# A change to a kernel

A Trainium2 kernel in raw Bass. Each change is traced through the code before it is run; then its result is given, and at the end why.

## The inputs

From the reference program:

~~~python
D_MODEL = 1024
BATCH = 1
SEQ = 1024
DEPTH = 1
DEC_BATCH = 8
DEC_SEQ = 1
PAST_LEN = 1024
PAGE_SIZE = 128
HEAD_DIM = 64
H_FOX = 6
H_SB = 6
FOX_W = H_FOX * HEAD_DIM
SB_W = H_SB * HEAD_DIM
D_LRU = D_MODEL - FOX_W - SB_W
LRU_BLOCKS = 4
LRU_BW = D_LRU // LRU_BLOCKS
LRU_C = 8.0
LRU_CONV = 4
D_FF = 2816
FFN_CONV = 3
Q_BLOCK = 128
DN_ALPHA = (2 * DEPTH) ** 0.25
DN_BETA = (8 * DEPTH) ** -0.25
LN_EPS = 1e-5
FGATE_BIAS = 3.0
IN_SIZES = (FOX_W, FOX_W, FOX_W, H_FOX, SB_W, SB_W, SB_W, D_LRU, D_LRU)
IN_SCALES = (1.0, 1.0, DN_BETA, 1.0, 1.0, 1.0, DN_BETA, 1.0, 1.0)
IN_SPLITS = tuple(int(v) for v in np.cumsum(IN_SIZES)[:-1])
kernel_name = "hybrid_fox_sb_rglru_step"
~~~

The reference program's inputs, by name, type and shape:

~~~text
x_prompt: float32 [1, 1024, 1024]
x_sample: float32 [8, 1, 1024]
cache_fox_k: float32 [1, 80, 128, 6, 64]
cache_fox_v: float32 [1, 80, 128, 6, 64]
cache_fox_logf: float32 [1, 80, 128, 6]
cache_sb_k: float32 [1, 80, 128, 6, 64]
cache_sb_v: float32 [1, 80, 128, 6, 64]
state_lru_h: float32 [1, 8, 256]
state_lru_conv: float32 [1, 8, 3, 256]
state_ffn_conv: float32 [1, 8, 2, 2816]
page_table: int32 [8, 8]
c_prompt: float32 [1, 1024]
c_sample: float32 [8, 1024]
w_ada: float32 [1, 1024, 6144]
b_ada: float32 [1, 6144]
w_in: float32 [1, 1024, 2822]
b_fgate: float32 [1, 6]
w_lru_conv: float32 [1, 4, 256]
b_lru_conv: float32 [1, 256]
w_rgate: float32 [1, 4, 64, 64]
b_rgate: float32 [1, 256]
w_igate: float32 [1, 4, 64, 64]
b_igate: float32 [1, 256]
lru_lambda: float32 [1, 256]
w_out: float32 [1, 1024, 1024]
ln1_g: float32 [1, 1024]
ln1_b: float32 [1, 1024]
w_up: float32 [1, 1024, 5632]
w_ffn_conv: float32 [1, 3, 2816]
b_ffn_conv: float32 [1, 2816]
w_down: float32 [1, 2816, 1024]
ln2_g: float32 [1, 1024]
ln2_b: float32 [1, 1024]
~~~

## The kernel

This version passes the check below. Parts that the changes do not touch are left out, as marked.

~~~python
import concourse.bass as bass
from concourse import mybir
from concourse.alu_op_type import AluOpType as ALU
from contextlib import ExitStack
F32 = mybir.dt.float32
F32R = mybir.dt.float32r
I32 = mybir.dt.int32
BF16 = mybir.dt.bfloat16
ACT = mybir.ActivationFunctionType
AX = mybir.AxisListType
ds = bass.ds
P = 128
def hybrid_step(nc, i, o):
    SEQ, D = i["x_prompt"].shape[1:]
    NB = i["x_sample"].shape[0]
    TOK = SEQ + NB
    NCH = 3
    CH = TOK // NCH
    KT = D // P
# ... lines 20 to 27 left out
    FT = DFF // P
# ... lines 29 to 38 left out
    with ExitStack() as ctx:
# ... lines 40 to 55 left out
        acts_raw = stR.enter_context(nc.sbuf_tensor("acts_raw", [P, KT, TOK], F32))
# ... lines 57 to 64 left out
        w_raw = sb("w_raw", [P, 4, KT, P])
# ... lines 66 to 195 left out
        HT = 2 * QC
        HK = KT // 2
# ... lines 198 to 203 left out
        u_a = sb9("u_a", [P, TOK])
        u_c = sb9("u_c", [P, TOK])
        u_p = sb9("u_p", [P, HT])
        u_b = sb9("u_b", [P, HT])
# ... lines 208 to 211 left out
        t_raw = st9.enter_context(nc.sbuf_tensor("t_raw", [P, 3, HK, HT], F32))
        g_raw = st9.enter_context(nc.sbuf_tensor("g_raw", [P, 2, 2, TOK], F32))
        st9.close()
        t4_raw = acts_raw[:, 0:HK, HT:TOK]
# ... lines 216 to 305 left out
        t_s = sem("t_s")
# ... lines 307 to 312 left out
        s_sum = sem("s_sum")
        w_c = sem("w_c")
        w_s = sem("w_s")
        u_pm = sem("u_pm")
        d_pm = sem("d_pm")
        d_ev = sem("d_ev")
        a_sn = sem("a_sn")
        v_c = sem("v_c")
        v_g = sem("v_g")
        u_d = sem("u_d")
        u_k = sem("u_k")
        u_g_ = sem("u_g_")
        u_h = sem("u_h")
        u_l = sem("u_l")
        y_b = sem("y_b")
        y_t = sem("y_t")
# ... lines 329 to 416 left out
        at = PRE
# ... lines 418 to 436 left out
        order = [("k", 0)]
# ... lines 438 to 453 left out
        AFTER = {16: "bias", 18: "kf", 19: "peak", 21: "level", 24: "own", 26: "vf", SB_Z + 2: "tail",
                 LATE + 8: "ks", LATE + 11: "vs", X1_AT + 9: "lru"}
# ... lines 456 to 468 left out
        at = PRE
# ... lines 470 to 513 left out
        PRE_Y = 3
# ... lines 515 to 519 left out
        def q4(ap):
            return ap.rearrange("p (j n) -> p j n", n=QC)
        def chunk_cols(j):
            return slice(j * QC, j * QC + QP)
        def tile_cols(tt):
            at = tt * P // QP * QC + tt * P % QP
            return slice(at, at + P)
# ... lines 527 to 538 left out
            return KT // 2 * (n // KT) + n % (KT // 2), n // (KT // 2) % 2
        A0_BANK = {3: 0, 0: 1, 2: 2, 1: 3}
        B0_BANK = {0: 4, 3: 5, 2: 6, 1: 7}
        P0_AT = {(0, 3): 1, (0, 0): 2, (0, 2): 3, (1, 0): 4, (1, 3): 5, (1, 2): 6}
        def acc(role, p):
# ... lines 544 to 553 stand in the diff
            for name in products(p) if p < FT else ("D0", "D1", "D2", "D3"):
                Q[p, name] = len(Q)
                if name[0] == "D":
                    n_d += 1
                    DONE[p, name] = 4 * n_d
                else:
                    n_u += 1
                    DONE[p, name] = 4 + n_u
        BY_Q = list(Q)
        def x_at(p, name):
            return BY_Q[Q[p, name] + 4] if Q[p, name] + 4 < len(BY_Q) else None
        def raw_of(p, name):
            at = 2 * (p % 2)
            if name[0] == "D" and p < FT:
                return w_raw[:, at + int(name[1]) % 2, 0:HK]
            if name[0] == "D":
                k, h = int(name[1]) // 2, int(name[1]) % 2
                return w_gated[:, k, 512 * h:512 * h + 512].rearrange("p (k n) -> p k n", n=P)
            return {"A11": w_raw[:, at, 0:HK], "A12": w_raw[:, at, HK:KT], "S4": w_raw[:, at, HK:KT], "A21": w_raw[:, at + 1, 0:HK],
                    "S2": s_blocks[:, 1], "S1": s_blocks[:, 0],
                    "S3": w_raw[:, at + 1, 0:HK], "A22": w_raw[:, at + 1, HK:KT]}[name]
# ... lines 575 to 581 stand in the diff
                n = int(name[1]) - 1
                return t_hi[:, n], t_lo[:, n]
            k, t = {"A11": (first, 0), "A12": (second, 0), "S4": (second, HT), "A22": (first, HT)}[name]
            return acts_hi[:, k, t:t + HT], acts_lo[:, k, t:t + HT]
        block = ctx.enter_context(nc.Block())
# ... lines 587 to 604 left out
        def _(sp):
# ... lines 606 to 618 left out
            sp.dma_start(x_rows[:, :, 0:D // 2], xv[:, :, 0:D // 2]).then_inc(s_x[0], 16)
# ... lines 620 to 622 left out
            for h in range(2):
                t = slice(h * TT // 2, (h + 1) * TT // 2)
                sp.dma_start(x_rows[:, t, D // 2:D], xv[:, t, D // 2:D]).then_inc(s_x[1 + h], 16)
# ... lines 626 to 650 left out
            def ring_free(n):
                if n < NRING:
                    sp.wait_ge(s_ko, 1)
                elif n - NRING < NKEYS:
# ... lines 655 to 701 left out
            def mix_load(t0, t1, half, done):
                cols = slice(SEQ // 2 * half, SEQ // 2 * half + SEQ // 2)
# ... lines 704 to 723 left out
                    sp.wait_ge(n_r, 6 * (n - 2) + 6)
                sp.dma_start(x_tile[:, n % 2], x_rows_d[:, tt]).then_inc(n_x[n % 2], 16)
            def pair_load(p):
                if p == 1:
                    sp.wait_ge(n_r, 6 * len(ORDER))
                elif p == 2:
                    sp.wait_ge(g_ws, KT + 4)
                else:
                    sp.wait_ge(w_s, Q[p - 2, "A22"] + 1)
                for j in range(2):
                    at = j * DFF + p * P
                    sp.dma_start(w_raw[:, 2 * (p % 2) + j], w_up[:, :, at:at + P]).then_inc(u_wl[p % 2], 16)
            def down_load(p):
# ... lines 737 to 745 stand in the diff
            pair_load(2)
            for p in range(2, FT, 2):
                pair_load(p + 1)
                down_load(p)
                if p + 2 < FT:
                    pair_load(p + 2)
            sp.wait_ge(w_s, Q[FT - 2, "A22"] + 1)
            for k in range(2):
                sp.dma_start(w_last[:, k], w_down[:, FT - 2 + k]).then_inc(y_wl, 16)
            sp.wait_ge(u_pm, DONE[FT - 1, "S3"])
            sp.dma_start(ln2g[:], i["ln2_g"].to_broadcast([P, D])).then_inc(y_b, 16)
            sp.dma_start(ln2b[:], i["ln2_b"].to_broadcast([P, D])).then_inc(y_b, 16)
# ... lines 758 to 768 left out
            for c in range(2):
                half = slice(512 * c, 512 * c + 512)
# ... lines 771 to 782 left out
        def _(pool):
# ... lines 784 to 807 left out
            nc.gpsimd.memset(f_rk[:].bitcast(F32), 1.0).then_inc(s_fz, 1)
            G = nc.gpsimd
            for n in range(LASTC * KT):
                cols = chunk_cols(CHUNK[n // KT])
# ... lines 812 to 823 stand in the diff
                G.tensor_tensor(s_blocks[:, 1], s_blocks[:, 0], a11, ALU.subtract).then_inc(s_sum, 1)
                G.tensor_tensor(a21, a11, a21, ALU.subtract).then_inc(s_sum, 1)
                pool.wait_ge(s_sum, s0 + 3)
                pool.wait_ge(w_s, Q[p, "A12"] + 1)
                G.tensor_tensor(a12, a12, s_blocks[:, 1], ALU.subtract).then_inc(s_sum, 1)
# ... lines 829 to 834 left out
        def _(dve):
# ... lines 836 to 846 left out
            nc.vector.tensor_reduce(sel[:], ident[:].rearrange("p (j c) -> p c j", c=32)[:, 0:NC], AX.X, ALU.add)
# ... lines 848 to 859 left out
            def split(n):
# ... lines 861 to 867 left out
                V.tensor_tensor(w_lo[:, slot, :, 0:cols], w_raw[:, slot, :, 0:cols], w_hi[:, slot, :, 0:cols].bitcast(F32),
                                ALU.subtract).then_inc(s_wlo, 1)
            def mod_pair(fh):
# ... lines 871 to 875 left out
                k = slice(KT + KT // 2 * fh, KT + KT // 2 * (fh + 1))
                nc.vector.tensor_scalar(modT[:, k], modT[:, k], 1.0, None, ALU.add).then_inc(s_one, 1)
            for fh in range(2):
                mod_pair(fh)
                for n in range(KT * fh, KT * fh + KT):
# ... lines 881 to 887 left out
                    nc.vector.tensor_tensor(acts_lo[:, f, h * 512:h * 512 + 512], h_full[:, n % 2],
                                            acts_hi[:, f, h * 512:h * 512 + 512].bitcast(F32), ALU.subtract).then_inc(s_hlo, 1)
# ... lines 890 to 897 left out
            nc.vector.tensor_tensor(acts_lo[:, :, SEQ:TOK], hs_full[:], acts_hi[:, :, SEQ:TOK].bitcast(F32), ALU.subtract).then_inc(s_hs, 1)
# ... lines 899 to 902 left out
            def reduce(r):
# ... lines 904 to 910 left out
                V.tensor_reduce(scores[:, kind, NPG // 2 * half:NPG // 2 * half + NPG // 2, b],
                                pages.rearrange("p a (h d) -> p a h d", d=HD), AX.X, ALU.add).then_inc(s_kd, 1)
# ... lines 913 to 920 left out
            def gates_sum():
# ... lines 922 to 931 left out
                step(V.tensor_tensor(fparts[:, 1].bitcast(F32R), fcum, fparts[:, 0], ALU.subtract))
# ... lines 933 to 1010 left out
            def set_up():
# ... lines 1012 to 1019 left out
                V.tensor_reduce(d_grp[:], ident[0:R48, 0:R48].rearrange("p (b h) -> p b h", h=H), AX.X, ALU.add)
                V.tensor_reduce(d_head[:], ident[:].rearrange("p (g c) -> p c g", c=32)[:, 0:H], AX.X, ALU.add)
# ... lines 1022 to 1030 left out
            def decode_step(g):
# ... lines 1032 to 1038 left out
                if g == 17:
# ... lines 1040 to 1043 left out
                    dstep(V.tensor_reduce(sums[:, 0], z_fox.rearrange("p k n -> p n k"), AX.X, ALU.max))
# ... lines 1045 to 1052 left out
                if g == 20:
                    dve.wait_ge(s_pm, JOB["peak"] + 1)
                    V.tensor_copy(d_small[:, 1:2], ps_dense[0:R48, P:P + 1])
                    emptied("peak", V.tensor_reduce(d_small[:, 0:1], ps_dense[0:R48, 0:P + 1], AX.X, ALU.max, negate=True))
# ... lines 1057 to 1087 left out
            def take_set(name):
# ... lines 1089 to 1095 left out
                acc, new = d_acc[:, kind, 0:cols], ps_dense[:, 0:cols]
                if n % NPG == 0:
                    emptied(name, V.tensor_copy(acc, new))
                else:
                    emptied(name, V.tensor_tensor(acc, acc, new, ALU.add))
# ... lines 1101 to 1110 left out
            def conv_step(t, ks):
                xr, xc = XR_BUF[t], XC_BUF[t]
                if ks[0] == 0:
# ... lines 1114 to 1116 left out
                for k in ks:
# ... lines 1118 to 1123 left out
                if ks[-1] == 2:
                    V.tensor_copy(lru_cols[:, t, 0:3], xr[:, SEQ - 3:SEQ])
                    rstep(V.tensor_copy(lru_cols[:, t, 4 + NB:4 + 2 * NB], xr[:, SEQ:TOK]))
                    RV["conv", t] = rd
            def lru_step(g):
# ... lines 1129 to 1159 left out
                for t in range(LT):
# ... lines 1161 to 1164 left out
                    if g == NU + 2:
                        rstep(V.tensor_copy(acts_hi[:, 2 * WT + t], x))
                        rstep(V.tensor_tensor(acts_lo[:, 2 * WT + t], x, acts_hi[:, 2 * WT + t].bitcast(F32), ALU.subtract))
            def mix_low(n):
                t, qb, c = UNITS[HALVES[n]]
                half = slice(qb // 4 * 512, qb // 4 * 512 + 512)
# ... lines 1171 to 1174 left out
                V.tensor_tensor(acts_lo[:, t, half] if last else mix_lo[:], mix_lo[:].bitcast(F32), hi, ALU.subtract).then_inc(v_l, 1)
            def split_into(m, slot, round_, hi, lo, nk=KT):
# ... lines 1177 to 1179 left out
                V.tensor_tensor(lo, w_raw[:, slot, 0:nk], hi.bitcast(F32), ALU.subtract).then_inc(g_ws, 1)
# ... lines 1181 to 1184 left out
            for g in range(NU + V_LAG):
# ... lines 1186 to 1205 left out
                if g == NU - 5:
# ... lines 1207 to 1211 left out
                    V.tensor_tensor(acts_lo[:, 0:2 * WT, SEQ:TOK], d_out[:], acts_hi[:, 0:2 * WT, SEQ:TOK].bitcast(F32), ALU.subtract).then_inc(o_l, 1)
# ... lines 1213 to 1223 left out
            k1 = slice(4 * KT, 5 * KT)
# ... lines 1225 to 1242 left out
            def h2_hi(c, fs=range(KT)):
                cols = chunk_cols(CHUNK[c])
                for f in fs:
# ... lines 1246 to 1248 left out
                    if c == LASTC:
                        dve.wait_ge(n_hi, n + 1)
                        V.tensor_tensor(acts_lo[:, f, cols], h2_full[:, n % 2, 0:QP], acts_hi[:, f, cols].bitcast(F32), ALU.subtract).then_inc(n_lo2, 1)
# ... lines 1252 to 1254 left out
            def norm_tile(n, tt):
# ... lines 1256 to 1274 left out
                V.tensor_scalar(dst, x, st[:, 12:13], st[:, 15:16], ALU.subtract, ALU.mult).then_inc(n_r, 1)
# ... lines 1276 to 1289 left out
            def sample_acts(js):
                cols = slice(QS * js.start, QS * js.stop)
# ... lines 1292 to 1297 left out
                V.tensor_tensor(lo, src, hi.bitcast(F32), ALU.subtract).then_inc(n_sa, 1)
            tv = 0
            def mix(out, in0, in1, op):
                nonlocal tv
                tv += 1
                V.tensor_tensor(out, in0, in1, op).then_inc(t_v, 1)
                dve.wait_ge(t_v, tv)
            b11, b21, b12, b22 = [(acts_hi[:, k, t:t + HT].bitcast(F32), acts_lo[:, k, t:t + HT].bitcast(F32))
                                  for t in (0, HT) for k in (slice(0, HK), slice(HK, KT))]
            t1, t2, t3 = [t_raw[:, n] for n in range(3)]
# ... lines 1308 to 1323 left out
            sample_acts(slice(1, NJ))
            h2_hi(2, range(2, 6))
            dve.wait_ge(o_pm, NJ * KT)
            sample_acts(slice(0, 1))
# ... lines 1328 to 1334 left out
            def sub(p, name):
                at = Q[p, name] % 4
                dve.wait_ge(w_c, Q[p, name] + 1)
                V.tensor_tensor(wq_lo[:, at], raw_of(p, name), wq_hi[:, at].bitcast(F32), ALU.subtract).then_inc(w_s, 1)
            def ahead(p, name):
                if x_at(p, name):
                    sub(*x_at(p, name))
            def t_sub(n, t):
                dve.wait_ge(t_c, n)
                V.tensor_tensor(t_lo[:, t], t_raw[:, t], t_hi[:, t].bitcast(F32), ALU.subtract).then_inc(t_s, 1)
# ... lines 1345 to 1352 stand in the diff
                    dve.wait_ge(u_l, p)
                ua, uc = q4(u_a[:]), q4(u_c[:])
                V.tensor_scalar(u_c[:], u_a[:], wc(2, p), vecT[:, A_BFC + p:A_BFC + p + 1], ALU.mult, ALU.add).then_inc(u_d, 1)
                dve.wait_ge(u_d, 3 * p + 1)
                for n in (1, 0):
                    d = 2 - n
                    V.scalar_tensor_tensor(out=uc[:, :, d:QP], in0=ua[:, :, 0:QP - d], scalar=wc(n, p), in1=uc[:, :, d:QP], op0=ALU.mult, op1=ALU.add)
                    V.scalar_tensor_tensor(out=uc[:, 1:NJ, 0:d], in0=ua[:, 0:NJ - 1, QP - d:QP], scalar=wc(n, p), in1=uc[:, 1:NJ, 0:d], op0=ALU.mult, op1=ALU.add)
                    V.scalar_tensor_tensor(out=uc[:, :, QP:QC], in0=sfc[:, :, :, n, p], scalar=wc(n, p), in1=uc[:, :, QP:QC],
                                           op0=ALU.mult, op1=ALU.add).then_inc(u_d, 1)
                    if n == 1:
                        dve.wait_ge(u_d, 3 * p + 2)
            def gate(p):
                uc = q4(u_c[:])
                dve.wait_ge(u_g_, p + 1)
                if p == 0:
# ... lines 1369 to 1378 stand in the diff
                if p >= FT - 2:
                    V.tensor_copy(g_smp[:, p % 2].rearrange("p (j n) -> p j n", n=QS), uc[:, :, QP:QC]).then_inc(y_gs, 1)
                V.tensor_copy(g_buf[:, p % 2, 0], u_c[:]).then_inc(u_h, 1)
                dve.wait_ge(u_h, p + 1)
                V.tensor_tensor(g_buf[:, p % 2, 1], u_c[:], g_buf[:, p % 2, 0].bitcast(F32), ALU.subtract).then_inc(u_l, 1)
            def first_half(p):
                dve.wait_ge(u_pm, DONE[p, "A12"])
                dve.wait_ge(a_sn, 3 * (p - 1) + 1)
                dve.wait_ge(u_k, p)
                dve.wait_ge(u_d, 3 * p)
                V.tensor_tensor(q4(u_a[:])[:, 0:2], q4(u_p[:]), acc("a", p), ALU.add).then_inc(v_c, 1)
            def second_half(p, name, role):
                dve.wait_ge(u_pm, DONE[p, name])
                dve.wait_ge(a_sn, 3 * (p - 1) + 2)
                if role == "d":
                    dve.wait_ge(v_c, VC(p, 2))
                V.tensor_tensor(q4(u_a[:])[:, 2:4], q4(u_a[:])[:, 2:4], acc(role, p), ALU.add).then_inc(v_c, 1)
            def other_half(p):
                dve.wait_ge(a_sn, 3 * (p - 1) + 3)
                V.tensor_tensor(q4(u_b[:]), q4(u_b[:]), acc("c", p), ALU.add).then_inc(v_c, 1)
            def gate_weights():
                dve.wait_ge(y_gr, 1)
                dve.wait_ge(y_wl, 32)
                for k in range(2):
                    V.tensor_tensor(w_gated[:, k], w_last[:, k], y2_bank(2).rearrange("p a n -> p (a n)"), ALU.mult).then_inc(y_w, 1)
            def down_add(p, j):
# ... lines 1405 to 1411 stand in the diff
                        V.tensor_tensor(smp[:, 2 * h:2 * h + 2], smp[:, 2 * h:2 * h + 2], bank[:, :, QP:QC], ALU.add).then_inc(d_ev, 1)
            dve.wait_ge(n_lo, LASTC * KT)
            dve.wait_ge(n_lo2, KT)
            mix(t1, *b12, ALU.add)
            sub(1, "A11")
            mix(t2, *b22, ALU.add)
            sub(1, "A12")
            mix(t3, t2, t1, ALU.subtract)
            mix(t1, t1, b11[0], ALU.subtract)
            sub(1, "A21")
            conv(0)
            mix(t1, t1, b11[1], ALU.subtract)
            sub(1, "A22")
# ... lines 1425 to 1449 stand in the diff
                    gate_weights()
                ahead(p, "S1")
                if p == FT - 1:
                    second_half(p, "S4", "d")
                    ahead(p, "S4")
                    conv(p)
                    other_half(p)
                    ahead(p, "S3")
                else:
                    other_half(p)
                    ahead(p, "S3")
                    if p % 2 == 0:
# ... lines 1462 to 1468 stand in the diff
                    ahead(p, "S4")
                    conv(p)
                ahead(p, "A22")
            gate(FT - 1)
            def samples_last():
                dve.wait_ge(y_a, 1)
                V.tensor_tensor(smp_acc[:], smp_acc[:], y2_bank(PRE_Y)[:, 0, 0:KT * NB].rearrange("p (k b) -> p k b", b=NB), ALU.add).then_inc(y_a, 1)
# ... lines 1476 to 1479 left out
            def norm2(n):
                rows = P if YORDER[n] < TT else NB
                bank, y, st = y2_flat(n)[0:rows], y_tile[n % NY][0:rows], ln_st[0:rows, n % 2]
                for c in range(2):
                    dve.wait_ge(y_t, n + 1 + (c if n >= LAST_Y else 0))
# ... lines 1485 to 1494 left out
                V.scalar_tensor_tensor(out=y, in0=bank, scalar=st[:, 12:13], in1=ln2g[0:rows], op0=ALU.subtract, op1=ALU.mult).then_inc(y_g, 1)
# ... lines 1496 to 1499 left out
                if n >= LAST_Y:
                    dve.wait_ge(y_d, 4 * n + 4)
                    dve.wait_ge(y_g, n + 1)
                    for c in range(2):
                        half = slice(512 * c, 512 * c + 512)
                        V.scalar_tensor_tensor(out=y[:, half], in0=y[:, half], scalar=st[:, 15:16], in1=ln2b[:, half], op0=ALU.mult, op1=ALU.add).then_inc(y_z, 1)
            for n in range(len(YORDER)):
                if n == PRE_Y:
# ... lines 1508 to 1510 left out
        def _(act):
# ... lines 1512 to 1536 left out
            def mod_rows(n, slot, bank, reused=True):
# ... lines 1538 to 1540 left out
                nc.scalar.activation(ada_rows[:, slot], bank, ACT.Copy).then_inc(s_arow, 1)
# ... lines 1542 to 1557 left out
            smps = {"kf": o["s_fox_k"], "vf": o["s_fox_v"], "ks": o["s_sb_k"], "vs": o["s_sb_v"]}
            def evict(u):
# ... lines 1560 to 1564 left out
                if c == 0:
                    if (kind, x) == ("v", 0):
                        act.wait_ge(s_atr, ADA_N)
                    elif kind == "v":
                        act.wait_ge(t_m, 2 * TURN["v", x - 1] + 2)
                    elif kind == "k" and x >= 2:
                        act.wait_ge(f_s, UP * (x - 1))
                    elif kind == "q" and x >= WT:
                        act.wait_ge(s_fp, 2)
                        act.wait_ge(s_lo_, 32)
                    elif kind == "x" and x % 2 == 1:
                        act.wait_ge(r_d, RV["scan", 0])
                if kind == "f":
                    last = A.activation(lgT[:, a:a + CH], bank[0:H, 0:CH], ACT.Copy)
                elif kind == "x":
                    last = A.activation((XR_BUF, XG_BUF)[x % 2][x // 2][:, a:a + CH], bank[:, 0:CH], ACT.Copy)
                else:
                    if c == NCH - 1:
                        A.activation(smpT[:, smp_at(kind, x)], bank[:, b - a:CH], ACT.Copy)
                    if kind == "q":
                        last = A.activation(qT[:, x, a:b], bank[:, 0:b - a], ACT.Identity, scale=SCALE)
                    else:
                        last = A.activation((kT[:, x % 2] if kind == "k" else vT)[:, a:b], bank[:, 0:b - a], ACT.Copy)
                last.then_inc(s_pe, 1)
            def query_rows(kind, bank, done, count):
                if kind:
                    act.wait_ge(s_sq, 16)
                A.activation(smp_rows[0:NB, 0:W], bank[0:NB, 0:W], ACT.Copy).then_inc(done, 1)
                act.wait_ge(done, count)
                act.dma_start(sq_scr[:, kind * W:kind * W + W], smp_rows[0:NB, 0:W]).then_inc(s_sq, 16)
            ROWS = ("kf", "vf", "ks", "vs")
            def rows_out(name):
# ... lines 1597 to 1601 left out
                A.activation(smp_rows[0:NB, 0:W], ps_dense[0:NB, 0:W], ACT.Copy).then_inc(s_pe, 1)
                act.wait_ge(s_pe, JOB[name] + 1)
                act.dma_start(smps[name][0].rearrange("b t h d -> (b t) (h d)"), smp_rows[0:NB, 0:W]).then_inc(s_rows, 16)
            def lru_out():
                act.wait_ge(s_pm, JOB["lru"] + 1)
                act.wait_ge(s_rows, 16 * 4)
                A.activation(lru_rows, psA[0:RWS, 1, 0:DL], ACT.Copy).then_inc(s_pe, 1)
# ... lines 1609 to 1613 left out
            def gate(name):
                g, t, c = "ri".index(name[0]), int(name[1]), int(name[2])
                act.wait_ge(s_pm, JOB[name] + 1)
                if (g, t, c) == (0, 1, 0):
                    act.wait_ge(t_m, 2 * TURN["v", NP2 - 1] + 2)
                at = (A_BR, A_BI)[g] + t
                A.activation((RG_BUF, IG_BUF)[g][t][:, c * CH:c * CH + CH], ps_dense[:, 0:CH], ACT.Sigmoid,
                             bias=vecT[:, at:at + 1]).then_inc(s_pe, 1)
            def before_dense(g):
                if BEFORE.get(g, "f")[0] in "ri":
                    gate(BEFORE[g])
            def after_values(g):
# ... lines 1626 to 1628 left out
                elif name == "lru":
                    lru_out()
                elif name and name[0] in "ri":
                    gate(name)
# ... lines 1633 to 1665 left out
            def to_tokens(kind, x):
# ... lines 1667 to 1678 left out
                for half in range(2):
                    if half:
                        act.wait_ge(t_m, n + 2)
                    A.activation(tok[:, slot, half * TT // 2:(half + 1) * TT // 2].rearrange("p t n -> p (t n)"), psT[:, half], ACT.Copy).then_inc(t_e, 1)
# ... lines 1683 to 1685 left out
            def take_turned(u):
# ... lines 1687 to 1689 left out
                for hd in range(2):
                    act.wait_ge(t_m, 2 * TURN["u", u] + hd + 1)
                    A.activation(pt[:, u % 2, hd, 0:n], psT[:, hd, 0:n], ACT.Copy).then_inc(t_e, 1)
# ... lines 1693 to 1699 left out
            def odds(u):
# ... lines 1701 to 1709 left out
                elif x == 0:
# ... lines 1711 to 1713 left out
            def take_values(u):
                t, qb, c = UNITS[u]
                act.wait_ge(v_m, u + 1)
                half = slice(qb // 4 * 512, qb // 4 * 512 + 512)
                hi = qT[:, t, half].bitcast(F32R) if u != HALVES[-1] else acts_hi[:, t, half]
                A.activation(hi, ps_val, ACT.Copy).then_inc(v_h, 1)
# ... lines 1720 to 1722 left out
                A.activation(mix_lo[:].bitcast(F32), ps_val, ACT.Copy).then_inc(v_e, 1)
# ... lines 1724 to 1727 left out
            def w_cast(n):
                act.wait_ge(s_wl[n % 2], 16 * (n // 2 + 1))
                act.wait_ge(s_pm, JOB[NCH * (n - 1) - 1] + 1)
                A.activation(w_hi[:, n % 2], w_raw[:, n % 2], ACT.Copy).then_inc(s_whi, 1)
# ... lines 1732 to 1782 left out
            def gate_evict(c, m):
                act.wait_ge(o_pm, c * KT + m + 1)
                if c == SAMPLED:
                    A.activation(smp_r[:, m], out_bank(c, m)[:, QP:QP + NB], ACT.Copy)
# ... lines 1787 to 1822 left out
            def first_out(half, j):
# ... lines 1824 to 1826 left out
                else:
                    act.wait_ge(u_pm, 2 * half + 2)
                A.activation((u_a[:], ub0)[half][:, j * QC:(j + 1) * QC], bank, ACT.Copy).then_inc(p0_c, 1)
            for f in range(KT):
                h2_evict(LASTC, f)
            def freed(p, name):
                n = Q[p, name]
                if n < 4:
                    act.wait_ge(u_pm, n + 1)
                    return
                old = BY_Q[n - 4]
                act.wait_ge(d_pm if old[1][0] == "D" else u_pm, DONE[old])
            def cast(p, name):
# ... lines 1840 to 1842 left out
                elif name[0] == "S":
                    act.wait_ge(s_sum, VC(p, int(name[1])))
                elif p == FT:
# ... lines 1846 to 1848 left out
                A.activation(wq_hi[:, Q[p, name] % 4], raw_of(p, name), ACT.Copy).then_inc(w_c, 1)
            def ahead(p, name):
                if x_at(p, name):
                    cast(*x_at(p, name))
            def t_cast(t):
                act.wait_ge(t_v, (5, 6, 3)[t])
# ... lines 1855 to 1861 stand in the diff
                    act.wait_ge(u_k, p)
                if n == 2:
                    act.wait_ge(v_g, p)
                act.wait_ge(u_pm, done)
                A.activation((q4(u_p[:]), q4(u_a[:])[:, 2:4], q4(u_b[:]))[n], acc("X", p), ACT.Copy).then_inc(a_sn, 1)
# ... lines 1867 to 1886 stand in the diff
            cast(1, "A11")
            first_out(0, 1)
            cast(1, "A12")
            cast(1, "A21")
            first_out(1, 1)
            cast(1, "A22")
            t_cast(2)
            gelu(0)
# ... lines 1895 to 1913 stand in the diff
                ahead(p, "S1")
                if p == FT - 1:
                    ahead(p, "S4")
                snap(p, 2)
                ahead(p, "S3")
                if p % 2 == 0:
                    for j in range(4):
                        ahead(p, "D%d" % j)
                if p < FT - 1:
                    ahead(p, "S4")
                ahead(p, "A22")
            gelu(FT - 1)
            act.wait_ge(y_f, 1)
            A.activation(ffn_rows[:], y2_bank(2)[0:NRF, 0, 0:2 * P].rearrange("r (c p) -> r c p", p=P), ACT.Copy).then_inc(y_f, 1)
# ... lines 1928 to 1937 left out
        def _(pe):
# ... lines 1939 to 1943 left out
            def ada(w, dst):
                for k in range(KT):
                    g = slice(k % 4 * 32, k % 4 * 32 + 32)
# ... lines 1947 to 2002 left out
            def dense(u, ks=range(KT), ready=None):
# ... lines 2004 to 2008 left out
                elif u >= 2:
                    pe.wait_ge(s_pe, u - 1)
                bank = dense_bank(u)
                for k in ks:
# ... lines 2013 to 2017 left out
                if ks[-1] == KT - 1:
# ... lines 2019 to 2049 left out
            def scores_of(u):
# ... lines 2051 to 2058 left out
                elif u >= 2:
                    pe.wait_ge(b_z, u - HALF_U - 1)
                rows, keys = slice(qb * P, qb * P + P), slice(512 * c, 512 * c + n)
                bank = score_bank(u)
                diag = ends(u)
                for hd in range(2):
                    r = slice(HD * hd, HD * hd + HD)
                    last = nc.tensor.matmul(bank[:, hd, 0:n], qT[r, t, rows], kT[r, t % 2, keys], start=True, stop=not fox and not diag)
                if fox:
                    for hd in range(2):
                        r = slice(64 * hd + 32 * (t % 2), 64 * hd + 32 * (t % 2) + 4)
# ... lines 2070 to 2087 left out
            def values(u):
# ... lines 2089 to 2097 left out
                for b in range(width(u) // P):
                    kb = 4 * c + b
                    for hd in range(2):
                        r = slice(HD * hd, HD * hd + HD)
# ... lines 2102 to 2121 left out
            def aux(name):
# ... lines 2123 to 2128 left out
                elif name == "peak":
# ... lines 2130 to 2133 left out
                elif name == "level":
                    pe.wait_ge(d_d, DV["level"])
                    last = nc.tensor.matmul(ps_dense[:, 0:R48], ones_w[0:R48], d_diag[:], start=True, stop=True)
                elif name == "own":
                    pe.wait_ge(d_d, DV["own"])
                    last = nc.tensor.matmul(ps_dense[0:NB, 0:R48], d_grp[:], d_diag[:], start=True, stop=True)
                elif name in ("kf", "vf", "ks", "vs"):
                    at = (2 if name[0] == "k" else 4) + (name[1] == "s")
                    last = query_rows(at, ps_dense)
                elif name == "lru":
# ... lines 2144 to 2147 left out
                elif name[0:2] in ("fv", "sv"):
                    last = values_products("fs".index(name[0]), int(name[2:]))
                elif name[0:2] in ("fo", "so"):
# ... lines 2151 to 2154 left out
                else:
                    g, t, c = "ri".index(name[0]), int(name[1]), int(name[2])
                    pe.wait_ge(r_d, RV["conv", t])
# ... lines 2158 to 2192 left out
            def out_mms(c, m, ks):
                a, b = SPANS[c]
                for k in ks:
# ... lines 2196 to 2200 left out
            def out_early(g):
# ... lines 2202 to 2205 left out
                elif g == NU:
# ... lines 2207 to 2235 left out
            def to_rows(dst, tt):
                cols = tile_cols(tt) if tt < TT else slice(0, NB)
# ... lines 2238 to 2288 left out
            def first_up(half, j, ks=range(KT)):
                bank = ps[:, (A0_BANK, B0_BANK)[half][j], 0:QC]
                for k in ks:
# ... lines 2292 to 2313 left out
            for j in (0, 3, 2):
                for ks in (range(0, 3), range(3, 6), range(6, KT)):
# ... lines 2316 to 2318 left out
                    last = first_up(1, j, ks)
# ... lines 2320 to 2322 left out
            for half in range(2):
                first_up(half, 1, range(0, HK)).then_inc(u_pm, 1)
                first_up(half, 1, range(HK, KT)).then_inc(u_pm, 1)
            def product(p, name, role, opens_):
                at, (hi, lo), bank = Q[p, name] % 4, acts_of(name), acc(role, p)
                pe.wait_ge(w_s, Q[p, name] + 1)
                for k in range(HK):
                    for w, a in ((wq_hi, hi), (wq_hi, lo), (wq_lo, hi)):
                        for c in range(2):
                            last = nc.tensor.matmul(bank[:, c], w[:, at, k], a[:, k, c * QC:(c + 1) * QC],
                                                    start=opens_ and k == 0 and w is wq_hi and a is hi, stop=k == HK - 1 and w is wq_lo,
                                                    skip_group_check=not opens_)
                last.then_inc(u_pm, 1)
            def down_block(p, j):
                at = Q[p, "D%d" % j] % 4
                hi, lo = [w[:, at].rearrange("p k n -> p (k n)").rearrange("p (k n) -> p k n", k=2) for w in (wq_hi, wq_lo)]
                pe.wait_ge(w_s, Q[p, "D%d" % j] + 1)
                for m in (2 * j, 2 * j + 1):
                    cols = slice(m % 2 * P, m % 2 * P + P)
                    for h in range(2):
# ... lines 2343 to 2353 stand in the diff
                                    at_ = (2 * h + c) * QC
# ... lines 2355 to 2378 stand in the diff
                    nc.tensor.matmul(bank[:, f // 4, f % 4 * P:f % 4 * P + P], resT[:, f, cols], ident[:],
                                     start=f % 4 == 0, stop=f % 4 == 3, is_transpose=True, skip_group_check=True)
            def gate_rows():
                pe.wait_ge(v_c, VC(FT - 1, 1))
                for m in range(KT):
# ... lines 2384 to 2418 stand in the diff
                    for j in range(4):
                        down_block(p, j)
# ... lines 2421 to 2426 stand in the diff
                    tile_rows(0)
                pe.wait_ge(a_sn, 3 * (p - 1) + 3)
                pe.wait_ge(t_s, 4)
                product(p, "A22", "X", False)
            def tile_down(at, k, hs=range(2)):
                bank, cols = y2_bank(at), tile_cols(YSEQ[at])
                for w, x in ((wq_hi, 0), (wq_lo, 0), (wq_hi, 1)):
                    for h in hs:
                        last = nc.tensor.matmul(bank[:, h], g_buf[:, k, x, cols], w[:, Q[FT, "D%d" % (2 * k + h)] % 4].rearrange("p k n -> p (k n)"),
                                                start=False, stop=k == 1 and x == 1, skip_group_check=True)
                return last
            pe.wait_ge(u_l, FT - 1)
            pe.wait_ge(w_s, Q[FT, "D1"] + 1)
            tile_down(0, 0)
            pe.wait_ge(u_k, FT)
            pe.wait_ge(y_w, 2)
            for c in range(2):
                last = nc.tensor.transpose(y2_bank(2)[0:NRF, 0, c * P:c * P + P], ffn_cols[:, 5 * c:5 * c + 5].rearrange("p r f -> p (r f)"), ident[:])
            last.then_inc(y_f, 1)
            pe.wait_ge(v_c, VC(FT - 1, 4))
            tile_rows(1)
            tile_down(1, 0)
            pe.wait_ge(y_f, 2)
            tile_rows(2)
            tile_down(2, 0)
            pe.wait_ge(u_l, FT)
            pe.wait_ge(w_s, Q[FT, "D3"] + 1)
            for at in range(PRE_Y):
                tile_down(at, 1).then_inc(y_t, 1)
            pe.wait_ge(y_gs, 2)
            for m in range(KT):
                for k in range(2):
                    last = nc.tensor.matmul(y2_bank(PRE_Y)[:, 0, m * NB:(m + 1) * NB], w_last[:, k, m * P:m * P + P], g_smp[:, k],
                                            start=k == 0, stop=k == 1)
            last.then_inc(y_a, 1)
            for at in range(PRE_Y + 1, len(YSEQ)):
                if at == PRE_Y + 4:
# ... lines 2464 to 2466 left out
                if YSEQ[at] == TT:
                    pe.wait_ge(y_a, 4)
                    to_rows(y2_bank(at), TT).then_inc(y_t, 1)
                    continue
                tile_rows(at)
                tile_down(at, 0)
                if at < len(YSEQ) - 1:
                    tile_down(at, 1).then_inc(y_t, 1)
                else:
                    for h in range(2):
                        tile_down(at, 1, range(h, h + 1)).then_inc(y_t, 1)
# ... lines 2478 to 2505 left out
~~~

## The check

Each version is built for the chip and then run in the instruction-level simulator with its race detector on. The run must end, and the outputs must be finite and agree with the reference within bounds. A version can fail by a data race, a semaphore race, a deadlock, NaN or inf, wrong values, a read of memory that it has not written, or a refusal by the build. The simulator fills memory that was never written with NaN and refuses most reads of bytes that still belong to an earlier tile. The race detector takes semaphore waits and drains, with what follows from them, as order. Queue order serves between TensorE's matmuls and transposes, except in the row-tile case below; on another engine it does not order a compute instruction's write after an earlier compute instruction's read, whatever the distance. It also counts as data races, when nothing orders them, two engines on one PSUM bank and 32-partition quadrant, reads included; two matmuls from different row tiles of one tiling mode into one bank and quadrant; and two Pool instructions in which different Q7 cores both read or both write the same 16 partitions, the cores being counted from each operand's start partition. A wait on an engine's compute instruction covers its earlier compute instructions. Most reads of SBUF or PSUM bytes last written under another tensor's name are refused, padding included.

## Change 1, to the kernel above

~~~diff
--- before.py
+++ after.py
@@ -544,10 +544,13 @@
             k = ("X", "a", "c", "d").index(role) + p - 1
             return ps[:, k % 4 * 2:k % 4 * 2 + 2, 0:QC]
         def products(p):
-            if p == 1:
-                return ("A11", "A12", "A21", "A22")
+            if p < PLAIN:
+                return ("A11", "A12", "A21", "A22", *(("D0", "D1", "D2", "D3") if p % 2 == 0 else ()))
             tail = ("S4", "S3") if p == FT - 1 else ("S3", *(("D0", "D1", "D2", "D3") if p % 2 == 0 else ()), "S4")
             return ("A11", "A12", "S2", "S1", *tail, "A22")
+        PLAIN = 3
+        WHOLE = {1: ("ac", "Xd"), 2: ("Xa", "dc")}
+        D_ROLES = {p: "aX" if p < PLAIN else "da" for p in range(2, FT, 2)}
         Q, DONE = {}, {}
         n_u = n_d = 0
         for p in range(1, FT + 1):
@@ -575,7 +578,7 @@
         def d_loads(p, j):
             return 16 * (2 * (p // 2 - 1) + j // 2 + 1)
         def VC(p, n):
-            return 4 * (p - 2) + n
+            return 4 * (p - PLAIN) + n
         def acts_of(name):
             first, second = slice(0, HK), slice(HK, KT)
             if name in ("S1", "S2", "S3"):
@@ -737,9 +740,10 @@
                 for j in range(4):
                     if j == 0:
                         sp.wait_ge(w_s, Q[p, "A11"] + 1)
-                        sp.wait_ge(s_sum, VC(p, 3))
+                        if p >= PLAIN:
+                            sp.wait_ge(s_sum, VC(p, 3))
                     else:
-                        sp.wait_ge(w_s, Q[p, ("S3", "D0", "D1")[j - 1]] + 1)
+                        sp.wait_ge(w_s, Q[p, ("S3" if p >= PLAIN else "A21", "D0", "D1")[j - 1]] + 1)
                     src = w_down[:, p - 2:p, 2 * P * j:2 * P * j + 2 * P]
                     sp.dma_start(raw_of(p, "D%d" % j).rearrange("p (a k) n -> p a (k n)", a=2), src).then_inc(d_wl[j % 2], 16)
             pair_load(1)
@@ -812,12 +816,12 @@
                 pool.wait_ge(n_hi, n + 1)
                 G.tensor_tensor(acts_lo[:, n % KT, cols], h2_full[:, n % 2, 0:QP], acts_hi[:, n % KT, cols].bitcast(F32), ALU.subtract).then_inc(n_lo, 1)
             pool.wait_ge(n_lo2, KT)
-            for p in range(2, FT):
+            for p in range(PLAIN, FT):
                 at, s0 = 2 * (p % 2), VC(p, 0)
                 a11, a12 = w_raw[:, at, 0:HK], w_raw[:, at, HK:KT]
                 a21, a22 = w_raw[:, at + 1, 0:HK], w_raw[:, at + 1, HK:KT]
                 pool.wait_ge(u_wl[p % 2], 32 * ((p + 1) // 2))
-                if p >= 3:
+                if p > PLAIN:
                     pool.wait_ge(w_s, Q[p - 1, "S1"] + 1)
                 G.tensor_tensor(s_blocks[:, 0], a21, a22, ALU.add).then_inc(s_sum, 1)
                 pool.wait_ge(s_sum, s0 + 1)
@@ -1345,8 +1349,8 @@
             def conv(p):
                 if p == 0:
                     dve.wait_ge(p0_c, 2 * NJ - 1)
-                elif p == 1:
-                    dve.wait_ge(a_sn, 2)
+                elif p < PLAIN:
+                    dve.wait_ge(a_sn, 3 * p - 1)
                 else:
                     dve.wait_ge(v_c, VC(p, 3 if p == FT - 1 else 4))
                 if p:
@@ -1369,10 +1373,10 @@
                     dve.wait_ge(p0_c, 2 * NJ)
                     V.tensor_tensor(u_c[:], u_c[:], ub0, ALU.mult).then_inc(v_g, 1)
                 else:
-                    dve.wait_ge(v_c, VC(p, 4)) if p > 1 else dve.wait_ge(a_sn, 3)
+                    dve.wait_ge(v_c, VC(p, 4)) if p >= PLAIN else dve.wait_ge(a_sn, 3 * p)
                     dve.wait_ge(u_pm, DONE[p, "A22"])
                     V.tensor_tensor(uc[:, 2:4], uc[:, 2:4], q4(u_b[:]), ALU.mult)
-                    V.tensor_tensor(uc[:, 0:2], uc[:, 0:2], acc("X", p), ALU.mult).then_inc(v_g, 1)
+                    V.tensor_tensor(uc[:, 0:2], uc[:, 0:2], acc(WHOLE[p][1][0] if p < PLAIN else "X", p), ALU.mult).then_inc(v_g, 1)
                 dve.wait_ge(v_g, p + 1)
                 if p >= 2:
                     dve.wait_ge(d_pm, 16 * (p // 2))
@@ -1405,7 +1409,7 @@
                 for m in (2 * j, 2 * j + 1):
                     res, smp = q4(resT[:, m]), smp_acc[:, m].rearrange("p (j n) -> p j n", n=QS)
                     for h in range(2):
-                        bank = acc("da"[h], p)
+                        bank = acc(D_ROLES[p][h], p)
                         dve.wait_ge(d_pm, 16 * (p // 2 - 1) + 2 * m + h + 1)
                         V.scalar_tensor_tensor(out=res[:, 2 * h:2 * h + 2, 0:QP], in0=bank[:, :, 0:QP], scalar=modT[:, 5 * KT + m, 0:1],
                                                in1=res[:, 2 * h:2 * h + 2, 0:QP], op0=ALU.mult, op1=ALU.add)
@@ -1425,25 +1429,30 @@
             mix(t2, t2, t1, ALU.subtract)
             gate(0)
             ahead(1, "A11")
-            dve.wait_ge(u_pm, DONE[1, "A21"])
-            mix(t4_raw, b21[0], t2, ALU.subtract)
-            t_sub(3, 1)
             ahead(1, "A12")
+            conv(1)
             ahead(1, "A21")
             ahead(1, "A22")
-            t_sub(3, 0)
-            conv(1)
-            t_sub(3, 2)
-            for p in range(2, FT):
+            t_sub(2, 0)
+            gate(1)
+            ahead(2, "A11")
+            t_sub(2, 2)
+            ahead(2, "A12")
+            conv(2)
+            dve.wait_ge(u_pm, DONE[2, "A21"])
+            mix(t4_raw, b21[0], t2, ALU.subtract)
+            ahead(2, "A21")
+            t_sub(3, 1)
+            ahead(2, "A22")
+            for j in range(4):
+                down_add(2, j)
+                ahead(2, "D%d" % j)
+            mix(t4_raw, t4_raw, b21[1], ALU.add)
+            for p in range(PLAIN, FT):
                 ahead(p, "A11")
-                if p == 2:
-                    gate(1)
                 first_half(p)
                 ahead(p, "A12")
-                if p > 2:
-                    gate(p - 1)
-                if p == 2:
-                    mix(t4_raw, t4_raw, b21[1], ALU.add)
+                gate(p - 1)
                 ahead(p, "S2")
                 second_half(p, "S1", "c")
                 if p == FT - 1:
@@ -1462,7 +1471,7 @@
                         for j in range(4):
                             down_add(p, j)
                             ahead(p, "D%d" % j)
-                    if p == 2:
+                    if p == PLAIN:
                         dve.wait_ge(t_c, 4)
                         V.tensor_tensor(acts_lo[:, 0:HK, HT:TOK], t4_raw, acts_hi[:, 0:HK, HT:TOK].bitcast(F32), ALU.subtract).then_inc(t_s, 1)
                     second_half(p, "S4", "d")
@@ -1855,7 +1864,7 @@
                 A.activation(t_hi[:, t], t_raw[:, t], ACT.Copy).then_inc(t_c, 1)
             def snap(p, n):
                 done = DONE[p, ("A11", "S2", "S3")[n]]
-                if n == 0 and p >= 3:
+                if n == 0 and p > PLAIN:
                     act.wait_ge(v_c, VC(p - 1, 1))
                 if n == 1:
                     act.wait_ge(u_d, 3 * p)
@@ -1867,20 +1876,23 @@
             def gelu(p):
                 if p == 0:
                     act.wait_ge(p0_c, 2 * NJ - 1)
-                elif p == 1:
-                    act.wait_ge(a_sn, 2)
+                elif p < PLAIN:
+                    act.wait_ge(a_sn, 3 * p - 1)
                 else:
                     act.wait_ge(v_c, VC(p, 3 if p == FT - 1 else 4))
                 A.activation(ffn_cols[:, 0:2, p], u_a[:, TOK - 2 - QS:TOK - QS], ACT.Copy)
                 A.activation(ffn_cols[:, 2:2 + NB, p].rearrange("p (j n) -> p j n", n=QS), q4(u_a[:])[:, :, QP:QC], ACT.Copy).then_inc(u_k, 1)
                 act.wait_ge(u_d, 3 * p + 3)
                 A.activation(u_c[:], u_c[:], ACT.Gelu_apprx_tanh).then_inc(u_g_, 1)
-            def whole(n):
-                act.wait_ge(u_pm, DONE[1, ("A12", "A12", "A22")[n]])
+            def whole(p, n):
+                role = (WHOLE[p][0] + WHOLE[p][1][1])[n]
+                act.wait_ge(u_pm, DONE[p, ("A12", "A12", "A22")[n]])
                 if n < 2:
-                    act.wait_ge(u_d, 3)
-                    act.wait_ge(u_k, 1)
-                A.activation((q4(u_a[:])[:, 0:2], q4(u_a[:])[:, 2:4], q4(u_b[:]))[n], acc("acd"[n], 1), ACT.Copy).then_inc(a_sn, 1)
+                    act.wait_ge(u_d, 3 * p)
+                    act.wait_ge(u_k, p)
+                elif p > 1:
+                    act.wait_ge(v_g, p)
+                A.activation((q4(u_a[:])[:, 0:2], q4(u_a[:])[:, 2:4], q4(u_b[:]))[n], acc(role, p), ACT.Copy).then_inc(a_sn, 1)
             for half, js in ((0, (3, 0, 2)), (1, (0, 3, 2))):
                 for j in js:
                     first_out(half, j)
@@ -1895,19 +1907,29 @@
             ahead(1, "A11")
             t_cast(0)
             t_cast(1)
-            whole(0)
-            whole(1)
+            whole(1, 0)
+            whole(1, 1)
             ahead(1, "A12")
             ahead(1, "A21")
-            whole(2)
+            whole(1, 2)
             ahead(1, "A22")
-            for p in range(2, FT):
+            gelu(1)
+            ahead(2, "A11")
+            whole(2, 0)
+            whole(2, 1)
+            ahead(2, "A12")
+            ahead(2, "A21")
+            whole(2, 2)
+            ahead(2, "A22")
+            for j in range(4):
+                ahead(2, "D%d" % j)
+            for p in range(PLAIN, FT):
                 snap(p, 0)
                 ahead(p, "A11")
                 gelu(p - 1)
                 ahead(p, "A12")
                 snap(p, 1)
-                if p == 2:
+                if p == PLAIN:
                     act.wait_ge(t_v, 8)
                     A.activation(acts_hi[:, 0:HK, HT:TOK], t4_raw, ACT.Copy).then_inc(t_c, 1)
                 ahead(p, "S2")
@@ -2343,11 +2365,13 @@
                         unit = 16 * (p // 2 - 1) + 2 * m + h
                         if m:
                             pe.wait_ge(d_ev, unit - 1)
+                        elif p < PLAIN:
+                            pe.wait_ge(a_sn, 3 * p - 1)
                         elif h == 0:
                             pe.wait_ge(v_g, p)
                         else:
                             pe.wait_ge(v_c, VC(p, 1))
-                        bank = acc("da"[h], p)
+                        bank = acc(D_ROLES[p][h], p)
                         for k in range(2):
                             for w, n in ((hi, 0), (hi, 1), (lo, 0)):
                                 for c in range(2):
@@ -2355,24 +2379,35 @@
                                     last = nc.tensor.matmul(bank[:, c], w[:, k, cols], g_buf[:, k, n, at_:at_ + QC],
                                                             start=k == 0 and w is hi and n == 0, stop=k == 1 and w is lo)
                         last.then_inc(d_pm, 1)
-            def whole(name, roles):
-                at, ks = Q[1, name] % 4, slice(0, HK) if name[2] == "1" else slice(HK, KT)
-                pe.wait_ge(w_s, Q[1, name] + 1)
+            def whole(p, name):
+                at, ks = Q[p, name] % 4, slice(0, HK) if name[2] == "1" else slice(HK, KT)
+                roles = WHOLE[p][name[1] == "2"]
+                pe.wait_ge(w_s, Q[p, name] + 1)
                 for k in range(HK):
                     for w, a in ((wq_hi, acts_hi), (wq_hi, acts_lo), (wq_lo, acts_hi)):
                         for h in range(2):
-                            bank = acc(roles[h], 1)
+                            bank = acc(roles[h], p)
                             for c in range(2):
                                 last = nc.tensor.matmul(bank[:, c], w[:, at, k], a[:, ks.start + k, (2 * h + c) * QC:(2 * h + c + 1) * QC],
                                                         start=name[2] == "1" and k == 0 and w is wq_hi and a is acts_hi,
                                                         stop=name[2] == "2" and k == HK - 1 and w is wq_lo)
                 last.then_inc(u_pm, 1)
             pe.wait_ge(p0_c, 2 * NJ - 1)
-            whole("A11", "ac")
-            whole("A12", "ac")
+            whole(1, "A11")
+            whole(1, "A12")
             pe.wait_ge(p0_c, 2 * NJ)
-            whole("A21", "Xd")
-            whole("A22", "Xd")
+            whole(1, "A21")
+            whole(1, "A22")
+            pe.wait_ge(a_sn, 2)
+            whole(2, "A11")
+            whole(2, "A12")
+            pe.wait_ge(a_sn, 3)
+            pe.wait_ge(v_g, 2)
+            whole(2, "A21")
+            whole(2, "A22")
+            pe.wait_ge(u_l, 2)
+            for j in range(4):
+                down_block(2, j)
             def tile_rows(at):
                 bank, cols = y2_bank(at), tile_cols(YSEQ[at])
                 for f in range(KT):
@@ -2384,35 +2419,33 @@
                     last = nc.tensor.transpose(y2_bank(2)[:, m // 4, m % 4 * P:m % 4 * P + P],
                                                modT[:, 5 * KT + m, 0:1].to_broadcast([P, P]), ident[:])
                 last.then_inc(y_gr, 1)
-            for p in range(2, FT):
-                if p == 2:
-                    pe.wait_ge(a_sn, 1)
+            for p in range(PLAIN, FT):
+                if p == PLAIN:
+                    pe.wait_ge(d_ev, 15)
                 else:
                     pe.wait_ge(v_c, VC(p - 1, 1))
                     if p % 2 == 1:
                         pe.wait_ge(d_ev, 16 * (p // 2))
                 product(p, "A11", "X", True)
-                if p == 2:
-                    pe.wait_ge(a_sn, 2)
+                if p == PLAIN:
+                    pe.wait_ge(a_sn, 3 * (p - 1))
                 else:
                     pe.wait_ge(v_c, VC(p - 1, 3))
                 product(p, "A12", "a", True)
                 pe.wait_ge(a_sn, 3 * (p - 1) + 1)
-                pe.wait_ge(t_s, 1)
+                pe.wait_ge(t_s, 3)
                 product(p, "S2", "X", False)
                 if p == FT - 1:
                     gate_rows()
-                if p == 2:
-                    pe.wait_ge(a_sn, 3)
+                if p == PLAIN:
+                    pe.wait_ge(v_g, p)
                 else:
                     pe.wait_ge(v_c, VC(p - 1, 4))
-                pe.wait_ge(t_s, 2)
                 product(p, "S1", "c", True)
                 if p == FT - 1:
                     pe.wait_ge(v_g, p)
                     product(p, "S4", "d", True)
                 pe.wait_ge(a_sn, 3 * (p - 1) + 2)
-                pe.wait_ge(t_s, 3)
                 product(p, "S3", "X", False)
                 if p % 2 == 0:
                     pe.wait_ge(u_l, p)
@@ -2421,6 +2454,8 @@
                     pe.wait_ge(d_ev, 8 * p - 1)
                 if p < FT - 1:
                     pe.wait_ge(v_g, p)
+                    if p == PLAIN:
+                        pe.wait_ge(d_ev, 16)
                     product(p, "S4", "d", True)
                 if p == FT - 1:
                     pe.wait_ge(v_c, VC(FT - 1, 3))
~~~

### Trace

1. Hunks in order.
- `products`: p=1 and p=2 become plain, p=2 with D0..D3 after A22. `PLAIN`, `WHOLE` and `D_ROLES` are new; Q, DONE and PSUM roles move.
- `VC`: base 3, used on s_sum and v_c.
- `down_load`: s_sum wait only from p=3; j=1 waits on A21 for p=2.
- Pool loop starts at 3.
- `conv`, `gate`, `down_add`: a_sn counts and bank roles.
- DVE sequence: pairs 1 and 2 unrolled, t4 mixes moved.
- `snap`, `gelu`, `whole` on ACT; ACT sequence unrolled.
- PE `down_block` waits and roles; `whole(p, name)`; PE loop from 3 with d_ev 15, a_sn 6, v_g 3, d_ev 16.

2. Q by hand, with FT=22. p=1: A11..A22 = 0..3. p=2: A11 4, A12 5, A21 6, A22 7, D0 8, D1 9, D2 10, D3 11. p=3: A11 12, A12 13, S2 14, S1 15, S3 16, S4 17, A22 18. DONE on u_pm: p=1 is 5..8, p=2 is 9..12, p=3 starts at 13. The four `first_up` increments give the base of 4. D0..D3 of p=2 have DONE 4, 8, 12, 16 on d_pm, against four increments per `down_block`. The counts agree.

3. Are casts and subs issued in Q order? ACT: four casts for pair 1, then `ahead(1, ...)` gives Q4..7, `ahead(2,"A11".."A22")` gives Q8..11 and `ahead(2,"D0".."D3")` gives Q12..15. The loop at p=3 starts with `ahead(3,"A11")`, Q16. DVE has the same sequence. w_c and w_s therefore count as Q+1.

4. Pool sums: the loop begins at p=3 with s0=VC(3,0)=0 and s_sum at 0, and makes four increments a pair. `pool.wait_ge(u_wl[p % 2], 32 * ((p + 1) // 2))` at p=3 is 64 on u_wl[1], meaning pairs 1 and 3. This is sound. The last pair, p=21, has s0=72, which is 18 earlier pairs times four.

5. PSUM. acc index is role + p - 1, mod 4. p=1: X0 a1 c2 d3. p=2: X1 a2 c3 d0. `WHOLE[2]` puts A11/A12 in X,a (pairs 1,2), which pair 1's a,c held; `pe.wait_ge(a_sn, 2)` covers both. A21/A22 go to d,c (pairs 0,3), which pair 1's X,d held; a_sn 3 and v_g 2 cover those.
Down block 2 uses "aX" (2,1). a_sn 3*2-1=5 says both halves are copied out. For m≥1, d_ev≥unit-1: unit 2 needs 1, unit 15 needs 14, each the same bank's previous evacuation.
p=3: X is 2, freed by unit 14, so d_ev 15. a is 3, the old c copied by `whole(2, 2)`, a_sn 6. c is 0, the old d read by `gate(2)`, v_g 3. d is 1, the old X, d_ev 16. All close.

6. t tiles: t_v reaches 6 before the first t4 mix, and `t_cast` waits for 5, 6, 3. The t4 mixes make 7 and 8, and ACT waits for 8. t_c 2, 3 meet `t_sub(2, 0)`, `t_sub(2, 2)`, `t_sub(3, 1)`. t4_raw is written after DONE[2,"A21"], the last plain product with k in 0:HK. PE waits t_s 3 before S2 at p=3 and t_s 4 before A22. Where acts_raw is placed against acts_hi stands in omitted lines.

7. Does the unrolled start deadlock? PE A11 of p=2 needs a_sn 2; ACT gives that after u_d 3 and u_k 1. `gelu(1)` needs u_d 6 from `conv(1)`, which needs a_sn 2. `gate(1)` needs u_g_ 2 and a_sn 3, both ahead on ACT. D0's cast needs its load: SP needs w_s 5. D1's load needs 7, D2's 9, D3's 10. D0's sub needs only DONE[2,"A11"] and its load. `down_block` needs u_l 2 from `gate(1)`. No cycle appears.

8. w_raw under the new order. For p=2 `raw_of` gives `w_raw[:, at + int(name[1]) % 2, 0:HK]` with at=0: D0 and D2 use slot 0, D1 and D3 slot 1. First loads: j=0 waits w_s≥5 (A11 of slot 0 read by ACT and DVE) and the Pool does not touch pair 2, so dropping s_sum is harmless. j=1 waits w_s≥7, A21 consumed. j=2 waits w_s≥9, j=3 waits w_s≥10. Loads within the pair are ordered.

9. What next overwrites slots 0 and 1? SP runs `pair_load(p + 1)`, `down_load(p)`, then `pair_load(p + 2)`; at p=2 that is `pair_load(4)`. It writes `w_raw[:, 2 * (p % 2) + j]` in full, slots 0 and 1, after `sp.wait_ge(w_s, Q[p - 2, "A22"] + 1)`. Q[2,"A22"] was 14, behind D3 at 12, so that wait used to cover D3. It is now 7, so the wait is w_s≥8. SP already knows w_s≥10 from D3's load, so the wait adds nothing.
At that point D0 and D1 are consumed. D2 (Q10) is released only by w_s 11 and D3 (Q11) by w_s 12. The D3 DMA was issued immediately before.

10. Does anything else hold pair 4's load back? SP has no wait on d_wl there, and none on w_s 11 or 12. ACT's casts of D2 and D3 read slots 0 and 1, columns 0:HK, after their d_wl waits, and DVE's `sub` reads them again. Neither is ordered before the DMA writes of pair 4. The D3 write and the pair 4 write on slot 1 are also unordered: the Trainium skill's DMA page says two DMAs on one queue are not ordered and that only the completion semaphore orders them. The omitted start of `cast` can make ACT wait, but cannot hold SP.

11. Is it confined to p=2? For p=4 onward `products` keeps D0..D3 ahead of S4 and A22, so the same wait covers D3 at `pair_load(6)`. `pair_load(5)` waits on Q[3,"A22"], and pair 3 has no D. The fault is at pair 4 alone.

12. Weighing: the build sees legal operands, with no new allocation. Counts, banks and deadlock checks close. The unordered write of pair 4 over D2/D3 raw weights lacks an ordering edge on every schedule. Wrong values could follow, but the race detector should meet the conflict first. Forecast: a data race on w_raw slots 0 and 1.

Verdict before the run: it fails with a data race (chance of passing: 4 in 100).

### Result

The version failed with a data race.

~~~text
RaceCondition: Single-core race (core 0)
WRITE(w_raw) without proper synchronization with prior op WRITE(w_raw) that updates d_wl0 to 32, but this WRITE only waited on d_wl0 >= 16. Both are SDMA packets (numbered per (queue, engine) ring, over the whole run, in the order their producers registered them): prior is packets on HWDGE queue of SP (qSPDynamicHW) engines 0,1,2,3,4,5,6,7,8,9,10,11,12,13,14,15 (#354 on engine 0); current is packets on HWDGE queue of SP (qSPDynamicHW) engines 0,1,2,3,4,5,6,7,8,9,10,11,12,13,14,15 (#356 on engine 0): same ring (engine 0), but no packet from #354 up to (not including) #356 carries DMB or WB, and [cut]
Prior Instruction I-3060 :  SP DMACopy wait:S[w_s]>=9 out=[dt.float32@w_raw_set:[[4096, 128], [256, 2], [1, 256]]] in=[dt.float32@in_w_down_set+512:[[1024, 128], [131072, 2], [1, 256]]] queue=qSPDynamicHW mode=Copy oob_is_err=True cce_op=AluOpType.bypass single_packet=False ant_dge_precooked=True  update:S[d_wl0]+=16
Current Instruction I-3064 :  SP DMACopy wait:S[w_s]>=8 out=[dt.float32@w_raw_set:[[4096, 128], [128, 8], [1, 128]]] in=[dt.float32@in_w_up_set+512:[[5632, 128], [720896, 8], [1, 128]]] queue=qSPDynamicHW mode=Copy oob_is_err=True cce_op=AluOpType.bypass single_packet=False ant_dge_precooked=True  update:S[u_wl0]+=16
~~~

## Trying a fix

Steps 9 and 10 found this: `I-3064` is pair 4's load, whose `w_s>=8` comes from `Q[2, "A22"] + 1`, overwriting the D2 load `I-3060`, which takes `d_wl0` to 32. The message's ring text is cut. The repair must wait for D3, `w_s>=12`.

~~~diff
--- before.py
+++ after.py
@@ -733,5 +733,5 @@
                     sp.wait_ge(g_ws, KT + 4)
                 else:
-                    sp.wait_ge(w_s, Q[p - 2, "A22"] + 1)
+                    sp.wait_ge(w_s, Q[p - 2, products(p - 2)[-1]] + 1)
                 for j in range(2):
                     at = j * DFF + p * P
~~~

`products(2)[-1]` is D3, so pair 4 waits for `w_s>=12`: D2 and D3 have landed and both casts and subtractions have read them. Other pairs still end in A22. The wait adds no cycle: D3's subtraction needs its own load, already issued, and pair 2's A22 product, neither of which needs pair 4. A second fault in the moved t tiles, whose placement is left out, is the remaining risk; a pass is likely. Chance of passing: 85 in 100.

The patched version passed the check.

The pass confirms that the wait for D3 closes the race and that the check finds no second fault behind it; the patched version was not run on a chip. The patch cures the fault, though that D2 and D3 have landed rests on left-out lines of `cast`. It asks slightly more than the hazard on slot 0: that load needs only `w_s` 11, and it now waits for D3's split too. The end of `down_load` could hold the wait instead.

## Why change 1 failed

The rule is that of the Trainium skill's DMA page: sharing a queue does not order one DMA's write after another's; the issuing engine has to wait until the earlier one has completed. Before the change, D0 to D3 stood ahead of A22 in `products(2)`, so `pair_load(4)` waited for 15, beyond the 13 that marks D3 split.

On a chip. A chip could be harmed too: the DMA page gives no completion order on one queue, and nothing makes the new load wait for the casts and subtracts of D2 and D3. How often that shows in the output was not run.

The trace in hindsight. The forecast was right, by the right cause. Step 9 decided it, and its counts hold on a recount. Step 10 spelled out the write against write on slot 1; the message names the pair on slot 0, which step 9 had already left uncovered. Step 6 left the placing of `acts_raw` to omitted lines, and step 10 the start of `cast`. The patched version keeps the role, count and t4 changes of steps 2 to 7, so its pass clears them for the simulator only. Step 1 has pair 1 become plain; it already was, and only pair 2 changed. The "only" of step 7 is too strong: D0's `sub` also stands behind `gate(1)` in the Vector queue, and its cast behind `gelu(1)` on ACT; no cycle follows from that.

To carry over. When a change reorders a list of work items, recheck each wait that names one fixed item as the last of its group, and check that its new count, or some other order, still covers every read and every write of the buffer that must finish before the guarded write.
